# A change to a kernel

A Trainium2 kernel in raw Bass. Each change is traced through the code before it is run; then its result is given, and at the end why.

## The inputs

From the reference program:

~~~python
D_MODEL = 1024
BATCH = 1
SEQ = 256
DEPTH = 2
CHUNK = 64
Q_BLOCK = 128
MEM_LEN = 256
BRANCH_W = D_MODEL // 2
HEAD_DIM = 64
D_RNN = BRANCH_W
RNN_BLOCKS = 8
RNN_BLOCK_W = D_RNN // RNN_BLOCKS
CONV_W = 4
RG_C = 8.0
DSA_HEADS = BRANCH_W // HEAD_DIM
DSA_LATENT = 128
IDX_HEADS = 8
IDX_DIM = 64
TOPK_MAX = 256
FOX_HEADS = BRANCH_W // HEAD_DIM
MEM_HEADS = 4
MEM_HEAD_DIM = 128
NUM_BUCKETS = 32
MAX_DISTANCE = 128
D_FF = 2816
N_BRANCH = 3
EPS = 1e-6
NEG = -1e30
IN_SPLITS = (D_RNN, D_RNN,
             DSA_HEADS * HEAD_DIM, DSA_LATENT, IDX_HEADS * IDX_DIM, IDX_DIM, IDX_HEADS,
             FOX_HEADS * HEAD_DIM, FOX_HEADS * HEAD_DIM, FOX_HEADS * HEAD_DIM, FOX_HEADS,
             D_MODEL, D_MODEL, D_MODEL)
D_IN = sum(IN_SPLITS)
kernel_name = 'hybrid_chunk_causal_rglru_dsa_fox_block'
~~~

The reference program's inputs, by name, type and shape:

~~~text
x: float32 [1, 256, 1024]
mem: float32 [1, 256, 1024]
ffn1_norm: float32 [2, 1024]
ffn1_w_gu: float32 [2, 1024, 5632]
ffn1_w_down: float32 [2, 2816, 1024]
mix_norm: float32 [2, 1024]
w_in: float32 [2, 1024, 6864]
conv_w: float32 [2, 4, 512]
conv_b: float32 [2, 512]
rg_wa: float32 [2, 8, 64, 64]
rg_ba: float32 [2, 512]
rg_wx: float32 [2, 8, 64, 64]
rg_bx: float32 [2, 512]
rg_lambda: float32 [2, 512]
kv_norm: float32 [2, 128]
w_uk: float32 [2, 8, 64, 128]
w_uv: float32 [2, 8, 128, 64]
forget_bias: float32 [2, 8]
w_branch: float32 [2, 3, 512, 1024]
w_out: float32 [2, 1024, 1024]
xattn_norm: float32 [2, 1024]
mem_norm: float32 [2, 1024]
w_mq: float32 [2, 1024, 512]
w_mkv: float32 [2, 1024, 1024]
w_mo: float32 [2, 512, 1024]
ffn2_norm: float32 [2, 1024]
ffn2_w_gu: float32 [2, 1024, 5632]
ffn2_w_down: float32 [2, 2816, 1024]
t5_bias: float32 [32, 8]
final_norm: float32 [1024]
~~~

## The kernel

This version passes the check below. Parts that the changes do not touch are left out, as marked.

~~~python
from contextlib import ExitStack
import numpy as np
import concourse.bass as bass
from concourse import mybir
F32 = mybir.dt.float32
F32R = mybir.dt.float32r
ACT = mybir.ActivationFunctionType
ALU = mybir.AluOpType
AX_X = mybir.AxisListType.X
P = 128
SEQ = 256
D = 1024
KT = D // P
TT = SEQ // P
DEPTH = 2
D_FF = 2816
FT = D_FF // P
PAIRS = FT // 2
BW = 512
BT = BW // P
HD = 64
# ... lines 22 to 31 left out
UC = 2048
HALF = UC // 2
RING = 3
# ... lines 35 to 37 left out
T5_PAIR = 4
# ... lines 39 to 44 left out
SUMS_OF = (4, 4, 2, 4, 4, 4)
# ... lines 46 to 52 left out
IDX_SLOTS = 8
MEM_SLOTS = 4
def slot_of(k):
# ... lines 56 to 61 stand in the diff
        self.uses = [0, 0, 0, 0]
        self.job_of = {}
        self.sum_no = {}
        self.last_sums = []
        self.turn = 0
        for st, n in (("ffn1", 0), ("ffn2", 3)):
# ... lines 68 to 80 stand in the diff
        if bank is None:
            bank = self.turn = (self.turn + 1) % 4
        self.jobs[name] = len(self.jobs)
        self.bank[name], self.use[name] = bank, self.uses[bank]
        self.uses[bank] += 1
    def acc_job(self, name):
        self.jobs[name] = len(self.jobs)
    def unit(self, name):
        self.units[name] = len(self.units)
    def sum(self, name, last):
        if last:
            self.last_sums.append(name)
        else:
# ... lines 94 to 100 stand in the diff
            self.job((name, 0))
            self.job((name, 1))
            self.job_of[name] = (name, 1)
        else:
            self.job(name)
# ... lines 106 to 163 left out
PLAN = Plan()
UNITS = len(PLAN.units)
ROUNDS = UNITS // RING
JOBS = len(PLAN.jobs)
# ... lines 168 to 181 left out
def block_kernel(nc, t, out):
    ctx = ExitStack()
    with ctx:
        place = {}
        floor = 16512
        def at(name, shape, dtype=F32, over=None, skip=0):
            nbytes = 4 * int(np.prod(shape[1:]))
            if over is None:
                start = at.top
                at.top += (nbytes + 31) // 32 * 32
            else:
                start = place[over] + skip
            place[name] = start
            return nc.alloc_sbuf_tensor_at(name, shape, dtype, offset=start)
        at.top = floor
        raw = at("raw", [P, RING, UC])
# ... lines 198 to 206 stand in the diff
        fox_bias = at("fox_bias", [P, HEADS, SEQ], over="mem_x")
        mrg_lo = at("mrg_lo", [P, KT, SEQ], F32R, over="mem_x")
        xr = at("xr", [P, BT, SEQ + CONV_W])
# ... lines 210 to 218 left out
        o_hi0, o_lo0, o_hi1, o_lo1 = (at(name, [P, BT, SEQ], F32R) for name in ("o_hi0", "o_lo0", "o_hi1", "o_lo1"))
# ... lines 220 to 237 left out
        h_s = at("h_s", [P, 2, SEQ], over="lg")
        h_f = at("h_f", [P, 2, SEQ], over="lg", skip=2048)
        h_hi = at("h_hi", [P, 2, SEQ], F32R, over="pt")
# ... lines 241 to 246 stand in the diff
        f_l = at("f_l", [HEADS, SEQ], over="gate", skip=1024)
        f_cum = at("f_cum", [HEADS, SEQ], over="gate", skip=2048)
        ones8 = at("ones8", [HEADS, SEQ], over="gate", skip=3072)
        brow = at("brow", [HEADS, SEQ + P], over="gate")
        tab = at("tab", [HEADS, BUCKETS], over="gate", skip=2048)
# ... lines 252 to 280 left out
        work = ctx.enter_context(nc.psum_tensor("work", [P, 4, 512], F32))
        acc = ctx.enter_context(nc.psum_tensor("acc", [P, TT, D], F32))
        brow_dram = nc.dram_tensor("brow_dram", (HEADS, SEQ + P), F32)
        rows_dram = nc.dram_tensor("rows_dram", (HEADS, ROWS, SEQ + P), F32)
        cum_dram = nc.dram_tensor("cum_dram", (HEADS, SEQ), F32)
# ... lines 286 to 292 stand in the diff
        sum_used = sem("sum_used")
        bank_free = [sem(f"bank_free{b}") for b in range(4)]
        job_done = sem("job_done")
        acc_done = sem("acc_done")
        x_ready = sem("x_ready")
        x_in = [sem(f"x_in{tt}") for tt in range(TT)]
        gains_landed = sem("gains_landed")
        consts_landed = sem("consts_landed")
        params_landed = sem("params_landed")
# ... lines 302 to 308 stand in the diff
        consts_ready = sem("consts_ready")
        vec_ready = sem("vec_ready")
# ... lines 311 to 346 left out
        def wait_done(eng, l, name):
            eng.wait_ge(job_done, l * JOBS + PLAN.jobs[name] + 1)
        def wait_free(eng, l, name):
            b = PLAN.bank[name]
            eng.wait_ge(bank_free[b], l * PLAN.uses[b] + PLAN.use[name] + 1)
# ... lines 352 to 357 stand in the diff
                need[PLAN.bank[name]] = max(need.get(PLAN.bank[name], 0), PLAN.use[name] + 2)
            if free is not None:
                need[PLAN.bank[free]] = max(need.get(PLAN.bank[free], 0), PLAN.use[free] + 1)
            for b in sorted(need):
                eng.wait_ge(bank_free[b], l * PLAN.uses[b] + need[b])
        def bank_of(name):
            return bank_free[PLAN.bank[name]]
# ... lines 365 to 382 stand in the diff
                left()
# ... lines 384 to 390 stand in the diff
            eng.tensor_tensor(halves(w_lo, slot, kind, part), halves(raw, slot, kind, part),
                              halves(w_hi, slot, kind, part).bitcast(F32), ALU.subtract).then_inc(lo_ready, 1)
        def wait_sum(eng, l, name, more=0):
            eng.wait_ge(sum_used, l * PLAN.sums + more + PLAN.sum_no[name])
        def wait_left(eng, l, name):
            if name in PLAN.last_sums:
                eng.wait_ge(acc_done, l * 16 + 4 * (PLAN.last_sums.index(name) + 1))
            elif name in PLAN.sum_no:
                wait_sum(eng, l, name, 1)
            else:
                wait_done(eng, l, PLAN.job_of[name])
# ... lines 402 to 417 stand in the diff
            def load(l, u, src, dst=None):
                slot, turn, u0 = u
                sp.wait_ge(lo_ready, l * (2 * UNITS) + u0 * 2 + 2)
                sp.dma_start(dst if dst is not None else raw[:, slot, :], src).then_inc(landed[slot], 16)
            def cols(l, w, first, n, k0=0, kn=KT):
                return w[bass.ds(l, 1)].rearrange("o (k p) n -> p (o k) n", p=P)[:, k0:k0 + kn, first:first + n]
            def dst(u, kn, n=None):
                return raw[:, u[0], :].rearrange("p (k n) -> p k n", k=kn)
# ... lines 426 to 442 stand in the diff
            def branch(l, name, b, half):
                u = unit(name)
                src = t["w_branch"][bass.ds(l, 1), b].rearrange("o (k p) n -> p (o k) n", p=P)
                load(l, u, src[:, :, half * 512:half * 512 + 512], dst(u, BT))
# ... lines 447 to 455 left out
            for tt in range(TT):
                sp.dma_start(x[:, tt, :], t["x"][0].rearrange("(a p) d -> p a d", p=P)[:, tt, :]).then_inc(x_in[tt], 16)
# ... lines 458 to 507 left out
        def _(g):
# ... lines 509 to 523 left out
            def power(l, n, tt, diagonal=True):
                step = (SUMS_OF + SUMS_OF[:1])[n] // TT
                g.wait_ge(ssq_ready, l * SSQ + (sum(SUMS_OF[:n]) + step * (tt + 1)))
# ... lines 527 to 534 left out
                if diagonal:
                    g.drain()
                    e = g.tensor_scalar(diag[:, tt, :], ident[:], rstd[:, tt:tt + 1], None, ALU.mult)
                e.then_inc(rstd_ready, 1)
# ... lines 539 to 545 stand in the diff
             .then_inc(rows_stored, 16)
            g.wait_ge(rows_stored, 16)
# ... lines 548 to 557 left out
        def _(a):
            def squares(l, st):
                for b in range(2 * TT):
                    a.wait_ge(x_ready, l * 16 + (4 * st + b + 1))
# ... lines 562 to 568 left out
            def norm_his(l, n):
                a.wait_ge(gain_ready, l + 1)
                for k in range(KT):
                    norm_hi(l, n, k, act_hi, ("nt", n, k // 2))
            def copy_out(l, name, dst, src=None, scale=1.0):
# ... lines 574 to 616 stand in the diff
                    if j >= 2:
                        wait_evac(a, l, ("b" + kind[1] + "0", j % 2))
                    elif kind != "ga":
                        wait_evac(a, l, ("ba1" if kind == "gc" else "bc1", j % 2))
                    wait_done(a, l, name)
                    a.activation(gate[:, j % 2, :, :], ps2(name), ACT.Tanh, scale=0.5).then_inc(bank_of(name), 1)
                elif kind in ("qb", "qc", "kc"):
                    dst = {"qb": qb, "qc": qc, "kc": kc}[kind]
                    copy_out(l, name, dst[:, 2 * j:2 * j + 2, :])
                elif kind == "vc":
                    copy_out(l, name, vc[:, :, 256 * j:256 * j + 256])
                elif kind == "mk":
# ... lines 629 to 640 stand in the diff
            a.dma_start(tab[:], t["t5_bias"].rearrange("b h -> h b"), allow_slow_non_contiguous=True).then_inc(consts_landed, 16)
            a.dma_start(fb[:], t["forget_bias"].rearrange("l h -> h l"), allow_slow_non_contiguous=True).then_inc(consts_landed, 16)
            with a.Fori(0, DEPTH) as l:
# ... lines 644 to 646 left out
                first_split(l, 1)
                first_split(l, 2)
# ... lines 649 to 655 stand in the diff
                for j in range(2):
                    wait_done(a, l, f"gr{j}")
                    a.activation(gr[:, 2 * j:2 * j + 2, :], ps2(f"gr{j}"), ACT.Gelu_apprx_tanh)\
                     .then_inc(bank_of(f"gr{j}"), 1)
# ... lines 660 to 662 left out
                a.activation(ki[HD:P, :], ps("ki")[0:HD, 0:SEQ], ACT.Copy).then_inc(bank_of("ki"), 1)
# ... lines 664 to 671 left out
                for i in range(IDX_SLOTS):
                    blk, h, base, m = slot_of(i)
# ... lines 674 to 723 left out
                for s in range(STREAM + 3):
# ... lines 725 to 729 left out
                    if 0 <= s - 2 < STREAM:
                        k = s - 2
                        blk, h, base, m = slot_of(k)
# ... lines 733 to 740 left out
                    if 8 <= s - 3 < STREAM:
                        k = s - 3
                        blk, h, base, m = slot_of(k)
# ... lines 744 to 759 left out
                                 ps(("ql", k))[:, 0:2 * P].rearrange("p (h t) -> p h t", h=2))
# ... lines 761 to 823 left out
        def _(v):
            def norm_lo(l, n, k, hi, lo, name, order):
                if k % 2 == 0:
                    v.wait_ge(act_hi_ready, l * 40 + (order * 8 + k + 2))
# ... lines 828 to 834 stand in the diff
            def residual(l, st, scale):
                for b in range(2 * TT):
                    cols = slice((b % 2) * 512, (b % 2) * 512 + 512)
                    v.wait_ge(acc_done, l * 16 + (4 * st + b + 1))
# ... lines 839 to 872 stand in the diff
                    for half in range(2):
                        g2 = gate[:, half, :, :]
                        m2 = merged[:, 4 * j + 2 * half:4 * j + 2 * half + 2, :]
                        wait_done(v, l, (name, half))
                        if kind == "ba":
                            wait_evac(v, l, f"ga{2 * j + half}")
                            v.scalar_tensor_tensor(out=m2, in0=g2, scalar=1.0, in1=ps2((name, half)), op0=ALU.add,
                                                   op1=ALU.mult).then_inc(bank_of((name, half)), 1)
                            continue
                        wait_evac(v, l, f"g{kind[1]}{2 * j + half}")
# ... lines 883 to 886 left out
                        e.then_inc(bank_of((name, half)), 1)
# ... lines 888 to 897 left out
            with v.Fori(0, DEPTH) as l:
# ... lines 899 to 903 left out
                for c in (1, 2):
                    for part in range(2):
                        split_lo(v, l, (c, 0, c), part)
# ... lines 907 to 913 stand in the diff
                v.tensor_copy(nat[:], ps("nat")[:, 0:TT * NAT].rearrange("p (a n) -> p a n", a=TT))\
                 .then_inc(bank_of("nat"), 1)
                splits(v, split_lo, l, "misc")
# ... lines 917 to 919 left out
                for tt in range(TT):
                    v.scalar_tensor_tensor(out=c_nat[:, tt, :], in0=nat[:, tt, HEADS:HEADS + LAT], scalar=rstd[:, tt:tt + 1],
                                           in1=kvg[:], op0=ALU.mult,
                                           op1=ALU.mult).then_inc(c_ready, 1)
# ... lines 924 to 926 left out
                v.tensor_copy(ch[:, 7, :], ps("chan")[:, 7 * BT:8 * BT]).then_inc(bank_of("chan"), 1)
                wait_evac(v, l, "xr0")
# ... lines 929 to 941 left out
                for i in range(IDX_SLOTS):
                    blk, h, base, m = slot_of(i)
# ... lines 944 to 1008 left out
                for s in range(STREAM + 3):
                    if s < STREAM:
                        blk, h, base, m = slot_of(s)
# ... lines 1012 to 1039 left out
                    if 8 <= s - 3 < STREAM:
                        k = s - 3
                        blk, h, base, m = slot_of(k)
                        v.wait_ge(o_part, l * 20 + k + 1)
                        dst = (slice(base, base + HD), slice(m, m + 2), slice(blk * P, blk * P + P))
# ... lines 1045 to 1054 left out
                    if 2 <= s < 10:
                        k = s - 2
                        blk, h, base, m = slot_of(k)
                        v.wait_ge(o_part, l * 20 + k + 1)
                        dst = (slice(base, base + HD), slice(m, m + 2), slice(blk * P, blk * P + P))
# ... lines 1060 to 1112 left out
                for s in range(MEM_SLOTS):
                    v.wait_ge(o_part, l * 20 + 16 + s + 1)
                    dst = (slice(0, P), slice(2 * (s // 2), 2 * (s // 2) + 2), slice((s % 2) * P, (s % 2) * P + P))
                    v.tensor_tensor(o_lo[0][dst], ps(("mpv", s))[:, 0:2 * P].rearrange("p (h t) -> p h t", h=2),
                                    o_hi[0][dst].bitcast(F32), ALU.subtract).then_inc(bank_of(("mpv", s)), 1)
# ... lines 1118 to 1125 left out
            for tt in range(TT):
                v.wait_ge(rstd_ready, DEPTH * 12 + tt + 1)
                v.scalar_tensor_tensor(out=final_out[:, tt, :], in0=x[:, tt, :], scalar=rstd[:, tt:tt + 1],
                                       in1=final_gain[:], op0=ALU.mult, op1=ALU.mult).then_inc(out_ready, 1)
        @block.tensor
        def _(pe):
            def ready(l, u, part=1):
                slot, turn, u0 = u
                pe.wait_ge(lo_ready, l * (2 * UNITS) + u0 * 2 + (part + 1 + 2 * RING))
            def rows_over_rms(l, name, k, tt, src):
                return pe.matmul(ps2(name)[:, k % 2, tt * P:tt * P + P], src[:, tt, k * P:(k + 1) * P], diag[:, tt, :],
# ... lines 1137 to 1147 stand in the diff
            def columns(l, u, name, col, width, out_ps, x_hi, x_lo, kn, wait_k=None, last=True):
                slot = u[0]
                for k in range(kn):
# ... lines 1151 to 1157 stand in the diff
                                       start=(k == 0 and n == 0), stop=(k == kn - 1 and n == 2))
                return mm
            def two_tiles(l, name, col=0, x_hi=act_hi, x_lo=act_lo, kn=KT, job=None, wait_k=None, needs=()):
                job = job or name
                u = unit(name)
                wait_jobs(pe, l, needs, job)
                for m in range(2):
                    mm = columns(l, u, job, col + m * P, P, ps2(job)[:, m, :], x_hi, x_lo, kn,
                                 wait_k if m == 0 else None)
                mm.then_inc(job_done, 1)
            def rows(l, u, out_ps, cols, x_hi, x_lo):
                slot = u[0]
# ... lines 1170 to 1181 left out
            def sum_unit(l, u, a_hi, a_lo, k0, first, last, kk_wait=None):
                slot = u[0]
                def group(kk, tt, nh):
                    for n, (xx, ww) in enumerate(((a_hi, w_hi), (a_hi, w_lo), (a_lo, w_hi))):
                        mm = pe.matmul(acc[:, tt, nh * 512:nh * 512 + 512], xx[:, k0 + kk, tt * P:tt * P + P],
                                       ww[:, slot, kk * D + nh * 512:kk * D + nh * 512 + 512],
                                       start=(first and kk == 0 and n == 0), stop=(last and kk == 1 and n == 2),
                                       skip_group_check=True)
                    return mm
                if last:
                    ready(l, u)
                    if kk_wait:
                        kk_wait(1)
                    for tt in range(TT):
                        for nh in range(2):
                            for kk in range(2):
                                mm = group(kk, tt, nh)
                            mm.then_inc(acc_done, 1)
                else:
                    for kk in range(2):
                        ready(l, u, kk)
                        if kk_wait:
                            kk_wait(kk)
                        for tt in range(TT):
                            for nh in range(2):
# ... lines 1207 to 1236 stand in the diff
                    o = {"a": 0, "b": 0, "c": 1}[kind[1]]
                    if kind == "ba":
# ... lines 1239 to 1249 left out
            for b in range(4):
                pe.sem_inc(bank_free[b], 1)
            pe.sem_inc(lo_ready, 2 * RING)
            for tt in range(TT):
                pe.wait_ge(x_in[tt], 16)
                pe.sem_inc(x_ready, 2)
            pe.wait_ge(consts_ready, 1)
            pe.wait_ge(gains_landed, 5 * 16)
            pe.transpose(work[:, 0, 0:80], gains_in[:], ident[0:80, 0:80]).then_inc(setup_pe, 1)
            pe.wait_ge(vec_ready, 1)
            with pe.Fori(0, DEPTH) as l:
                transposes(l, 0)
# ... lines 1262 to 1268 stand in the diff
                wait_free(pe, l, "nat")
                rows(l, u, lambda tt: ps("nat")[:, tt * NAT:tt * NAT + NAT], (HD, MISC), act_hi, act_lo)\
                    .then_inc(job_done, 1)
                wait_free(pe, l, "chan")
                pe.wait_ge(params_landed, l * 192 + 192)
                pe.matmul(ps("chan")[:, 0:8 * BT], chan_in[:], ident[0:8 * BT, 0:8 * BT], start=True, stop=True)\
                  .then_inc(job_done, 1)
                two_tiles(l, "qi0")
                two_tiles(l, "qi1")
                for i in range(IDX_SLOTS):
                    blk, h, base, m = slot_of(i)
# ... lines 1280 to 1284 left out
                    mm.then_inc(job_done, 1)
                    if i == 3:
# ... lines 1287 to 1290 left out
                        mm.then_inc(job_done, 1)
# ... lines 1292 to 1312 left out
                for s in range(STREAM + 3):
# ... lines 1314 to 1323 left out
                    if 0 <= s - 2 < STREAM:
                        k = s - 2
                        blk, h, base, m = slot_of(k)
# ... lines 1327 to 1337 left out
                    if 8 <= s - 3 < STREAM:
                        k = s - 3
                        blk, h, base, m = slot_of(k)
# ... lines 1341 to 1345 left out
                    if s < STREAM:
                        blk, h, base, m = slot_of(s)
# ... lines 1348 to 1356 left out
                        mm.then_inc(job_done, 1)
                    if 8 <= s + 1 < STREAM:
                        k = s + 1
                        blk, h, base, m = slot_of(k)
                        wait_jobs(pe, l, ["qb0", "qb1"], ("ql", k))
                        for j in range(2):
                            mm = pe.matmul(ps(("ql", k))[:, j * P:j * P + P], w_uk[base:base + HD, m + j, :],
                                           qb[base:base + HD, m + j, blk * P:blk * P + P], start=True, stop=True)
                        mm.then_inc(job_done, 1)
                    if 13 <= s < 17:
# ... lines 1367 to 1371 left out
                        mm.then_inc(job_done, 1)
# ... lines 1373 to 1375 left out
                for j in range(4):
                    sum_unit(l, unit(f"out{j}"), mrg_hi, mrg_lo, 2 * j, j == 0, j == 3,
# ... lines 1378 to 1384 stand in the diff
                    for j in range(2):
                        h = 2 * (s // 2) + j
                        mm = pe.matmul(mem_logits(s)[:, j, :], mem_q[:, h, (s % 2) * P:(s % 2) * P + P],
                                       mem_k[:, h, :], start=True, stop=True)
                    mm.then_inc(job_done, 1)
                for j in range(2):
                    v_unit(l, f"mv{j}", mem_hi, mem_lo)
                    for s in (2 * j, 2 * j + 1):
# ... lines 1393 to 1398 left out
                        mm.then_inc(job_done, 1)
# ... lines 1400 to 1407 left out
                for j in range(2):
                    sum_unit(l, unit(f"mo{j}"), o_hi[0], o_lo[0], 2 * j, j == 0, j == 1,
                             lambda kk, j=j: wait_jobs(pe, l, [("mpv", 2 * j), ("mpv", 2 * j + 1)]))
# ... lines 1411 to 1429 left out
~~~

## The check

Each version is built for the chip and then run in the instruction-level simulator with its race detector on. The run must end, and the outputs must be finite and agree with the reference within bounds. A version can fail by a data race, a semaphore race, a deadlock, NaN or inf, wrong values, a read of memory that it has not written, or a refusal by the build. The simulator fills memory that was never written with NaN and refuses most reads of bytes that still belong to an earlier tile.

## Change 1, to the kernel above

~~~diff
--- before.py
+++ after.py
@@ -56,6 +56,13 @@
     blk, pr = (k % 8) // 4, k % 4
     h = HEAD_PAIRS[pr][0]
     return blk, h, HD * (h % 2), h // 2
+FFN_ORDER = [("tile", 0)]
+for _i in range(PAIRS - 2):
+    FFN_ORDER += [("tile", 2 * _i + 1), ("tile", 2 * _i + 2), ("down", _i)]
+FFN_ORDER += [("tile", FT - 3), ("tile", FT - 2), ("tile", FT - 1), ("down", PAIRS - 2), ("down", PAIRS - 1)]
+FFN_LOOP = PAIRS - 4
+UP_LOADS = [sum(FFN_ORDER[e][0] == "tile" for e in range(c, RING * PAIRS, RING)) for c in range(RING)]
+assert len(FFN_ORDER) == RING * PAIRS
 class Plan:
     def __init__(self):
         self.units, self.jobs, self.bank, self.use = {}, {}, {}, {}
@@ -68,13 +75,14 @@
             if st == "ffn2":
                 self.mix()
             self.norm(n)
-            for i in range(PAIRS):
-                for c in range(RING):
-                    self.units[(st, i, c)] = len(self.units)
-                self.job((st, 2 * i), 0)
-                self.job((st, 2 * i + 1), 1)
-                self.job_of[(st, i, 0)], self.job_of[(st, i, 1)] = (st, 2 * i), (st, 2 * i + 1)
-                self.sum((st, i, 2), i == PAIRS - 1)
+            for at, (kind, no) in enumerate(FFN_ORDER):
+                self.units[(st, at)] = len(self.units)
+                if kind == "tile":
+                    for g in range(2):
+                        self.job((st, no, g), 2 * (no % 2) + g)
+                    self.job_of[(st, at)] = (st, no, 1)
+                else:
+                    self.sum((st, at), at == len(FFN_ORDER) - 1)
         assert len(self.units) % RING == 0
         self.sums = len(self.sum_no)
     def job(self, name, bank=None):
@@ -94,7 +102,7 @@
             self.sum_no[name] = len(self.sum_no)
     def norm(self, n):
         for j in range(4):
-            self.job(("nt", n, j), j)
+            self.acc_job(("nt", n, j))
     def w_unit(self, name):
         self.unit(name)
         if name[0] == "b":
@@ -198,9 +206,9 @@
         w_hi = at("w_hi", [P, RING, UC], F32R)
         w_lo = at("w_lo", [P, RING, UC], F32R)
         x = at("x", [P, TT, D])
-        act_hi = at("act_hi", [P, KT, SEQ], F32R)
-        act_lo = at("act_lo", [P, KT, SEQ], F32R)
-        junk = at("junk", [P, 2 * TT, 512], over="act_hi")
+        act = at("act", [P, 2, KT, SEQ], F32R)
+        act_hi, act_lo = act[:, 0, :, :], act[:, 1, :, :]
+        junk = at("junk", [P, 2 * TT, 512], over="act")
         mem_x = at("mem_x", [P, TT, D])
         rg_i = at("rg_i", [P, BT, SEQ], over="mem_x")
         rg_a = at("rg_a", [P, BT, SEQ], over="mem_x", skip=4096)
@@ -241,6 +249,9 @@
         h_lo = at("h_lo", [P, 2, SEQ], F32R, over="pt", skip=2048)
         ql = at("ql", [P, 2, 2, P])
         ol = at("ol", [P, 2, 2, P])
+        gu_s = at("gu_s", [P, 2, 2, SEQ], over="ql")
+        last_hi = at("last_hi", [P, 2, SEQ], F32R, over="o_hi0")
+        last_lo = at("last_lo", [P, 2, SEQ], F32R, over="o_hi0", skip=2048)
         mem_pt = (pt, at("mem_pt", [P, 2, 2, 2, P], over="ql"))
         gate = at("gate", [P, 2, 2, SEQ])
         f_z = at("f_z", [HEADS, SEQ], over="gate")
@@ -286,7 +297,7 @@
         def sem(name):
             return ctx.enter_context(nc.semaphore(name))
         landed = [sem(f"landed{c}") for c in range(RING)]
-        up_landed = [sem(f"up_landed{c}") for c in range(2)]
+        up_landed = [sem(f"up_landed{c}") for c in range(RING)]
         misc_landed = sem("misc_landed")
         hi_ready = sem("hi_ready")
         lo_ready = sem("lo_ready")
@@ -302,7 +313,10 @@
         ssq_ready = sem("ssq_ready")
         rstd_ready = sem("rstd_ready")
         act_hi_ready = sem("act_hi_ready")
+        nt_evacuated = sem("nt_evacuated")
+        cross_ready = sem("cross_ready")
         silu_ready = sem("silu_ready")
+        h_f_ready = sem("h_f_ready")
         h_hi_ready = sem("h_hi_ready")
         h_lo_ready = sem("h_lo_ready")
         gain_ready = sem("gain_ready")
@@ -352,6 +366,8 @@
         def wait_evac(eng, l, name):
             b = PLAN.bank[name]
             eng.wait_ge(bank_free[b], l * PLAN.uses[b] + PLAN.use[name] + 2)
+        def wait_nt(eng, l, n, j):
+            eng.wait_ge(nt_evacuated, l * 16 + (4 * n + j + 1))
         def wait_jobs(eng, l, evacuated, free=None):
             need = {}
             for name in evacuated:
@@ -365,18 +381,21 @@
         def ps(name):
             return work[:, PLAN.bank[name], :]
         def ps2(name):
+            if name[0] == "nt":
+                return acc2(name[2])
             return work[:, PLAN.bank[name], :].rearrange("p (a b) -> p a b", a=2)
-        def mem_logits(s):
+        def acc2(s):
             return acc[:, s // 2, 512 * (s % 2):512 * (s % 2) + 512].rearrange("p (a b) -> p a b", a=2)
+        mem_logits = acc2
         def halves(tile, slot, u, part):
             if u == "misc":
                 return tile[:, slot, :].rearrange("p (k n) -> p k n", k=KT)[:, 4 * part:4 * part + 4, 0:MISC]
             return tile[:, slot, HALF * part:HALF * (part + 1)]
-        def split_hi(eng, l, u, part, left, misc=False, pair=None):
+        def split_hi(eng, l, u, part, left, misc=False, up=None):
             slot, turn, u0 = u
             if part == 0:
-                if pair is not None:
-                    eng.wait_ge(up_landed[slot], (l * (2 * PAIRS) + pair + 1) * 16)
+                if up is not None:
+                    eng.wait_ge(up_landed[slot], (l * (2 * UP_LOADS[slot]) + up + 1) * 16)
                 eng.wait_ge(landed[slot], (l * ROUNDS + turn + 1) * 16)
                 if misc:
                     eng.wait_ge(misc_landed, l * 32 + 32)
@@ -384,7 +403,7 @@
             kind = "misc" if misc else None
             eng.activation(halves(w_hi, slot, kind, part), halves(raw, slot, kind, part), ACT.Copy)\
                .then_inc(hi_ready, 1)
-        def split_lo(eng, l, u, part, left=None, misc=False, pair=None):
+        def split_lo(eng, l, u, part, left=None, misc=False, up=None):
             slot, turn, u0 = u
             eng.wait_ge(hi_ready, l * (2 * UNITS) + u0 * 2 + part + 1)
             kind = "misc" if misc else None
@@ -402,16 +421,28 @@
         def unit(name):
             u = PLAN.units[name]
             return u % RING, u // RING, u
-        def ffn_unit(st, i, c):
-            base = PLAN.units[(st, 0, 0)]
-            return c, i + base // RING, i * RING + (base + c)
+        def ffn_unit(st, at, i=0):
+            base = PLAN.units[(st, 0)]
+            return at % RING, i + (base + at) // RING, i * RING + (base + at)
+        def up_of(st, at, i=0):
+            if FFN_ORDER[at][0] == "down":
+                return None
+            earlier = sum(FFN_ORDER[e][0] == "tile" for e in range(at % RING, at, RING))
+            return i + (earlier + UP_LOADS[at % RING] * (st == "ffn2"))
+        def wait_tile(eng, l, st, no, i=0):
+            eng.wait_ge(job_done, l * JOBS + i * 4 + (PLAN.jobs[(st, no, 1)] + 1))
+        def wait_tile_bank(eng, l, st, no, g, more, i=0):
+            b = PLAN.bank[(st, no, g)]
+            eng.wait_ge(bank_free[b], l * PLAN.uses[b] + i + (PLAN.use[(st, no, g)] + more))
+        def tile_no(st, no):
+            return FT * (st == "ffn2") + no
         def splits(eng, split, l, name, parts=(0, 1)):
             u = PLAN.units[name] + RING
             misc = u == PLAN.units["misc"]
-            first = PLAN.units[("ffn2", 0, 0)]
-            pair = PAIRS if u in (first, first + 1) else None
+            first = PLAN.units[("ffn2", 0)]
+            up = up_of("ffn2", u - first) if first <= u < first + RING else None
             for part in parts:
-                split(eng, l, (u % RING, u // RING, u), part, lambda: wait_left(eng, l, name), misc, pair)
+                split(eng, l, (u % RING, u // RING, u), part, lambda: wait_left(eng, l, name), misc, up)
         block = ctx.enter_context(nc.Block())
         @block.sync
         def _(sp):
@@ -426,17 +457,23 @@
             def ffn(l, st, w_gu, w_down):
                 gu = w_gu[bass.ds(l, 1)].rearrange("o (k p) (g n) -> p (o k) g n", p=P, g=2)
                 dn = w_down[bass.ds(l, 1)].rearrange("o (f p) n -> p (o f) n", p=P)
-                def pair(i):
-                    for c in range(2):
-                        u = ffn_unit(st, i, c)
-                        d = raw[:, c, :].rearrange("p (k g n) -> p k g n", k=KT, g=2)
-                        load(l, u, gu[:, :, 0, bass.ds(i * (2 * P) + c * P, P)], d[:, :, 0, :])
-                        sp.dma_start(d[:, :, 1, :], gu[:, :, 1, bass.ds(i * (2 * P) + c * P, P)])\
-                          .then_inc(up_landed[c], 16)
-                    u = ffn_unit(st, i, 2)
-                    load(l, u, dn[:, bass.ds(i * 2, 2), :], dst(u, 2))
-                with sp.Fori(0, PAIRS) as i:
-                    pair(i)
+                def step(at, i=0):
+                    u = ffn_unit(st, at, i)
+                    kind, no = FFN_ORDER[at]
+                    if kind == "tile":
+                        d = raw[:, u[0], :].rearrange("p (k g n) -> p k g n", k=KT, g=2)
+                        load(l, u, gu[:, :, 0, bass.ds(i * (2 * P) + no * P, P)], d[:, :, 0, :])
+                        sp.dma_start(d[:, :, 1, :], gu[:, :, 1, bass.ds(i * (2 * P) + no * P, P)])\
+                          .then_inc(up_landed[u[0]], 16)
+                    else:
+                        load(l, u, dn[:, bass.ds(i * 2 + 2 * no, 2), :], dst(u, 2))
+                for at in range(4):
+                    step(at)
+                with sp.Fori(0, FFN_LOOP) as i:
+                    for at in range(4, 7):
+                        step(at, i)
+                for at in range(4 + RING * FFN_LOOP, RING * PAIRS):
+                    step(at)
             def w_in(l, name, col):
                 u = unit(name)
                 load(l, u, cols(l, t["w_in"], col, 256), dst(u, KT))
@@ -539,7 +576,7 @@
             for tt in range(TT):
                 power(0, 0, tt)
             g.wait_ge(brow_ready, 1)
-            g.wait_ge(job_done, PLAN.jobs[("ffn1", 2 * T5_PAIR)] + 1)
+            g.wait_ge(job_done, PLAN.jobs[("ffn1", 2 * T5_PAIR, 1)] + 1)
             g.dma_start(brow_dram[:, :], brow[:]).then_inc(brow_stored, 16)
             g.wait_ge(brow_stored, 16)
             g.dma_start(rows_dram[:, :, :], brow_dram[:, :].unsqueeze(1).to_broadcast([HEADS, ROWS, SEQ + P]))\
@@ -574,43 +611,61 @@
                 wait_done(a, l, name)
                 a.activation(dst, ps2(name) if src is None else src, ACT.Copy, scale=scale).then_inc(bank_of(name), 1)
             def ffn(l, st):
-                def hidden(i, c):
-                    f = PLAN.jobs[(st, 0)]
-                    a.wait_ge(job_done, l * JOBS + i * 2 + (f + c + 1))
-                    a.activation(h_s[:, c, :], work[:, c, 0:SEQ], ACT.Silu).then_inc(silu_ready, 1)
-                def hidden_hi(i, c):
-                    b = PLAN.use[(st, c)]
-                    a.wait_ge(bank_free[c], l * PLAN.uses[c] + i + (b + 2))
-                    if not (isinstance(i, int) and i == 0):
-                        wait_sum(a, l, (st, 0, 2), i)
-                    a.activation(h_hi[:, c, :], h_f[:, c, :], ACT.Copy).then_inc(h_hi_ready, 1)
-                def pair(i, last):
-                    def nxt(c, part):
-                        if not last:
-                            def left():
-                                if c < 2:
-                                    a.wait_ge(job_done, l * JOBS + i * 2 + (PLAN.jobs[(st, 0)] + c + 1))
-                                else:
-                                    wait_sum(a, l, (st, 0, 2), i + 1)
-                            split_hi(a, l, ffn_unit(st, i + 1, c), part, left,
-                                     pair=i + (1 + PAIRS * (st == "ffn2")) if c < 2 else None)
-                        elif st == "ffn1" and c < 2:
-                            split_hi(a, l, (c, PLAN.units["xr0"] // RING, PLAN.units["xr0"] + c), part,
-                                     lambda: wait_left(a, l, (st, i, c)))
-                    hidden(i, 0)
-                    nxt(0, 0)
-                    hidden_hi(i, 0)
-                    nxt(0, 1)
-                    hidden(i, 1)
-                    hidden_hi(i, 1)
-                    nxt(1, 0)
-                    nxt(1, 1)
-                    nxt(2, 0)
-                    nxt(2, 1)
-                pair(0, False)
-                with a.Fori(1, PAIRS - 1) as i:
-                    pair(i, False)
-                pair(PAIRS - 1, True)
+                def gated(no, i=0):
+                    c = no % 2
+                    wait_tile(a, l, st, no, i)
+                    for g in range(2):
+                        a.activation(gu_s[:, c, g, :], work[:, 2 * c + g, SEQ:2 * SEQ], ACT.Copy).then_inc(cross_ready, 1)
+                def silu(no, i=0):
+                    c = no % 2
+                    wait_tile_bank(a, l, st, no, 0, 2, i)
+                    a.activation(h_s[:, c, :], gu_s[:, c, 0, :], ACT.Silu).then_inc(silu_ready, 1)
+                def h_high(no, i=0, dst=h_hi):
+                    c = no % 2
+                    a.wait_ge(h_f_ready, l * (2 * FT) + i * 2 + (tile_no(st, no) + 1))
+                    a.activation(dst[:, c, :], h_f[:, c, :], ACT.Copy).then_inc(h_hi_ready, 1)
+                def nxt(at, part, i=0):
+                    kind, no = FFN_ORDER[at]
+                    def left():
+                        if kind == "tile":
+                            wait_tile(a, l, st, no, i)
+                        else:
+                            wait_sum(a, l, (st, at), i + 1)
+                    split_hi(a, l, ffn_unit(st, at + RING, i), part, left, up=up_of(st, at + RING, i))
+                def tile(at, i=0, high=True):
+                    no = FFN_ORDER[at][1]
+                    gated(no, i)
+                    nxt(at, 0, i)
+                    silu(no, i)
+                    nxt(at, 1, i)
+                    if high:
+                        h_high(no, i)
+                def triple(n, i=0):
+                    at = 1 + RING * n
+                    tile(at, i)
+                    tile(at + 1, i, False)
+                    wait_sum(a, l, (st, at + 2), i + 1)
+                    h_high(2 * n + 2, i)
+                    for part in range(2):
+                        nxt(at + 2, part, i)
+                tile(0)
+                triple(0)
+                with a.Fori(0, FFN_LOOP) as i:
+                    triple(1, i)
+                triple(PAIRS - 3)
+                at = RING * PAIRS - 5
+                tile(at)
+                gated(FT - 2)
+                nxt(at + 1, 0)
+                silu(FT - 2)
+                nxt(at + 1, 1)
+                h_high(FT - 2, dst=last_hi)
+                gated(FT - 1)
+                silu(FT - 1)
+                h_high(FT - 1, dst=last_hi)
+                if st == "ffn1":
+                    splits(a, split_hi, l, (st, at + 2))
+                    splits(a, split_hi, l, (st, at + 3))
             def filler(l, name):
                 kind, j = name[:2], int(name[2])
                 if kind[0] == "g" and kind != "gr":
@@ -629,12 +684,12 @@
                     copy_out(l, name, mem_k[:, 2 * j:2 * j + 2, :])
             def first_split(l, c):
                 def left():
-                    if c < 2:
-                        a.wait_ge(bank_free[c], l * PLAN.uses[c] + 1)
+                    if c == 0:
+                        a.wait_ge(bank_free[3], l * PLAN.uses[3] + 1)
                     else:
                         a.wait_ge(x_ready, l * 16 + 4)
                 for part in range(2):
-                    split_hi(a, l, (c, 0, c), part, left, pair=0 if c < 2 else None)
+                    split_hi(a, l, (c, 0, c), part, left, up=up_of("ffn1", c))
             for n, name in enumerate(("ffn1_norm", "mix_norm", "xattn_norm", "ffn2_norm", "mem_norm")):
                 a.dma_start(gains_in[16 * n:16 * n + 16, :], t[name].rearrange("l (k p) -> (l k) p", p=P))\
                  .then_inc(gains_landed, 16)
@@ -649,7 +704,7 @@
                 ffn(l, "ffn1")
                 squares(l, 1)
                 norm_his(l, 1)
-                splits(a, split_hi, l, ("ffn1", PAIRS - 1, 2))
+                splits(a, split_hi, l, ("ffn1", RING * PAIRS - 1))
                 for j in range(2):
                     copy_out(l, f"xr{j}", xr[:, 2 * j:2 * j + 2, CONV_W - 1:CONV_W - 1 + SEQ])
                     splits(a, split_hi, l, f"xr{j}")
@@ -828,7 +883,7 @@
                 e = v.scalar_tensor_tensor(out=lo[:, k, :], in0=ps2(name)[:, k % 2, :], scalar=gain[:, n, k:k + 1],
                                            in1=hi[:, k, :].bitcast(F32), op0=ALU.mult, op1=ALU.subtract)
                 if k % 2:
-                    e.then_inc(bank_of(name), 1)
+                    e.then_inc(nt_evacuated if name[0] == "nt" else bank_of(name), 1)
             def norm_los(l, n, order):
                 for k in range(KT):
                     norm_lo(l, n, k, act_hi, act_lo, ("nt", n, k // 2), order)
@@ -839,34 +894,57 @@
                     v.scalar_tensor_tensor(out=x[:, b // 2, cols], in0=acc[:, b // 2, cols], scalar=scale,
                                            in1=x[:, b // 2, cols], op0=ALU.mult, op1=ALU.add).then_inc(x_ready, 1)
             def ffn(l, st):
-                def hidden(i, c):
-                    v.wait_ge(silu_ready, l * (2 * FT) + i * 2 + (FT * (st == "ffn2") + c + 1))
-                    v.tensor_tensor(h_f[:, c, :], h_s[:, c, :], work[:, c, SEQ:2 * SEQ], ALU.mult)\
-                     .then_inc(bank_free[c], 1)
-                def hidden_lo(i, c):
-                    v.wait_ge(h_hi_ready, l * (2 * FT) + i * 2 + (FT * (st == "ffn2") + c + 1))
-                    v.tensor_tensor(h_lo[:, c, :], h_f[:, c, :], h_hi[:, c, :].bitcast(F32), ALU.subtract)\
+                def added(no, i=0):
+                    c = no % 2
+                    for g in range(2):
+                        v.wait_ge(cross_ready, l * (4 * FT) + i * 4 + (2 * tile_no(st, no) + g + 1))
+                        v.tensor_tensor(gu_s[:, c, g, :], gu_s[:, c, g, :], work[:, 2 * c + g, 0:SEQ], ALU.add)\
+                         .then_inc(bank_free[2 * c + g], 1)
+                def product(no, i=0):
+                    c = no % 2
+                    v.drain()
+                    v.wait_ge(silu_ready, l * (2 * FT) + i * 2 + (tile_no(st, no) + 1))
+                    v.tensor_tensor(h_f[:, c, :], h_s[:, c, :], gu_s[:, c, 1, :], ALU.mult).then_inc(h_f_ready, 1)
+                def h_low(no, i=0, hi=h_hi, lo=h_lo):
+                    c = no % 2
+                    v.wait_ge(h_hi_ready, l * (2 * FT) + i * 2 + (tile_no(st, no) + 1))
+                    v.tensor_tensor(lo[:, c, :], h_f[:, c, :], hi[:, c, :].bitcast(F32), ALU.subtract)\
                      .then_inc(h_lo_ready, 1)
-                def pair(i, last):
-                    def nxt(c, part):
-                        if not last:
-                            split_lo(v, l, ffn_unit(st, i + 1, c), part)
-                        elif st == "ffn1" and c < 2:
-                            split_lo(v, l, (c, PLAN.units["xr0"] // RING, PLAN.units["xr0"] + c), part)
-                    hidden(i, 0)
-                    nxt(0, 0)
-                    hidden_lo(i, 0)
-                    nxt(0, 1)
-                    hidden(i, 1)
-                    hidden_lo(i, 1)
-                    nxt(1, 0)
-                    nxt(1, 1)
-                    nxt(2, 0)
-                    nxt(2, 1)
-                pair(0, False)
-                with v.Fori(1, PAIRS - 1) as i:
-                    pair(i, False)
-                pair(PAIRS - 1, True)
+                def nxt(at, part, i=0):
+                    split_lo(v, l, ffn_unit(st, at + RING, i), part)
+                def tile(at, i=0, low=True):
+                    no = FFN_ORDER[at][1]
+                    added(no, i)
+                    nxt(at, 0, i)
+                    product(no, i)
+                    nxt(at, 1, i)
+                    if low:
+                        h_low(no, i)
+                def triple(n, i=0):
+                    at = 1 + RING * n
+                    tile(at, i)
+                    tile(at + 1, i, False)
+                    h_low(2 * n + 2, i)
+                    for part in range(2):
+                        nxt(at + 2, part, i)
+                tile(0)
+                triple(0)
+                with v.Fori(0, FFN_LOOP) as i:
+                    triple(1, i)
+                triple(PAIRS - 3)
+                at = RING * PAIRS - 5
+                tile(at)
+                added(FT - 2)
+                nxt(at + 1, 0)
+                product(FT - 2)
+                nxt(at + 1, 1)
+                h_low(FT - 2, hi=last_hi, lo=last_lo)
+                added(FT - 1)
+                product(FT - 1)
+                h_low(FT - 1, hi=last_hi, lo=last_lo)
+                if st == "ffn1":
+                    splits(v, split_lo, l, (st, at + 2))
+                    splits(v, split_lo, l, (st, at + 3))
             def filler(l, name):
                 kind, j = name[:2], int(name[2])
                 if kind[0] == "b":
@@ -907,7 +985,7 @@
                 ffn(l, "ffn1")
                 residual(l, 0, 0.5)
                 norm_los(l, 1, 1)
-                splits(v, split_lo, l, ("ffn1", PAIRS - 1, 2))
+                splits(v, split_lo, l, ("ffn1", RING * PAIRS - 1))
                 for name in ("xr0", "xr1", "gr0", "gr1"):
                     splits(v, split_lo, l, name)
                 wait_done(v, l, "nat")
@@ -1137,11 +1215,11 @@
                                  start=True, stop=True)
             def transposes(l, n):
                 place = (0, 1, 4, 5)[n]
-                for j in range(4):
-                    wait_free(pe, l, ("nt", n, j))
                 for tt in range(TT):
                     pe.wait_ge(rstd_ready, l * 12 + (2 * place + tt + 1))
                     for k in range(KT):
+                        if tt == 0 and k == KT // 2:
+                            pe.wait_ge(x_ready, l * 16 + (4 * n + 4))
                         mm = rows_over_rms(l, ("nt", n, k // 2), k, tt, x)
                         if tt == TT - 1 and k % 2:
                             mm.then_inc(job_done, 1)
@@ -1151,7 +1229,7 @@
                     if k % (kn // 2) == 0:
                         ready(l, u, k // (kn // 2))
                     if wait_k is not None and k % 2 == 0:
-                        wait_evac(pe, l, (wait_k[0], wait_k[1], k // 2))
+                        wait_nt(pe, l, wait_k, k // 2)
                     first = k * (UC // kn) + col
                     for n, (xx, ww) in enumerate(((x_hi, w_hi), (x_hi, w_lo), (x_lo, w_hi))):
                         mm = pe.matmul(out_ps, ww[:, slot, first:first + width], xx[:, k, :],
@@ -1207,30 +1285,45 @@
                                 mm = group(kk, tt, nh)
                     mm.then_inc(sum_used, 1)
             def ffn(l, st, n):
-                def pair(i, first, last):
-                    for c in range(2):
-                        u = ffn_unit(st, i, c)
-                        b = PLAN.use[(st, c)]
-                        pe.wait_ge(bank_free[c], l * PLAN.uses[c] + i + (b + 1))
-                        for k in range(KT):
-                            if k % 4 == 0:
-                                ready(l, u, k // 4)
-                            if first and c == 0 and k % 2 == 0:
-                                wait_evac(pe, l, ("nt", n, k // 2))
-                            for g in range(2):
-                                at_w = k * 256 + g * P
-                                for q, (xx, ww) in enumerate(((act_hi, w_hi), (act_hi, w_lo), (act_lo, w_hi))):
-                                    mm = pe.matmul(work[:, c, g * SEQ:g * SEQ + SEQ], ww[:, c, at_w:at_w + P],
-                                                   xx[:, k, :], start=(k == 0 and q == 0 and g == 0),
-                                                   stop=(k == KT - 1 and q == 2), skip_group_check=True)
-                        mm.then_inc(job_done, 1)
-                    def hidden(kk):
-                        pe.wait_ge(h_lo_ready, l * (2 * FT) + i * 2 + (FT * (st == "ffn2") + kk + 1))
-                    sum_unit(l, ffn_unit(st, i, 2), h_hi, h_lo, 0, first, last, hidden)
-                pair(0, True, False)
-                with pe.Fori(1, PAIRS - 1) as i:
-                    pair(i, False, False)
-                pair(PAIRS - 1, False, True)
+                def gate_up(at, i=0):
+                    u = ffn_unit(st, at, i)
+                    no, slot = FFN_ORDER[at][1], u[0]
+                    c = no % 2
+                    for g in range(2):
+                        wait_tile_bank(pe, l, st, no, g, 1, i)
+                    for k in range(KT):
+                        if k % 4 == 0:
+                            ready(l, u, k // 4)
+                        if at == 0 and k % 2 == 0:
+                            wait_nt(pe, l, n, k // 2)
+                        for g in range(2):
+                            at_w = k * 256 + g * P
+                            pe.matmul(work[:, 2 * c + g, :], w_hi[:, slot, at_w:at_w + P], act[:, :, k, :],
+                                      start=(k == 0), stop=False, skip_group_check=True)
+                            mm = pe.matmul(work[:, 2 * c + g, 0:SEQ], w_lo[:, slot, at_w:at_w + P], act_hi[:, k, :],
+                                           start=False, stop=(k == KT - 1), skip_group_check=True)
+                            if k == KT - 1:
+                                mm.then_inc(job_done, 1)
+                def down(at, i=0, hi=h_hi, lo=h_lo):
+                    no = FFN_ORDER[at][1]
+                    def operand(kk):
+                        pe.wait_ge(h_lo_ready, l * (2 * FT) + i * 2 + (tile_no(st, 2 * no) + kk + 1))
+                    sum_unit(l, ffn_unit(st, at, i), hi, lo, 0, at == 3, at == RING * PAIRS - 1, operand)
+                for at in range(3):
+                    gate_up(at)
+                down(3)
+                with pe.Fori(0, FFN_LOOP) as i:
+                    gate_up(4, i)
+                    gate_up(5, i)
+                    down(6, i)
+                at = 4 + RING * FFN_LOOP
+                gate_up(at)
+                gate_up(at + 1)
+                down(at + 2)
+                for e in range(3):
+                    gate_up(at + 3 + e)
+                down(at + 6)
+                down(at + 7, hi=last_hi, lo=last_lo)
             def filler(l, name):
                 kind, j = name[:2], int(name[2])
                 if kind[0] == "b":
@@ -1262,7 +1355,7 @@
                 ffn(l, "ffn1", 0)
                 transposes(l, 1)
                 for n, name in enumerate(("xr0", "xr1", "gr0", "gr1")):
-                    two_tiles(l, name, wait_k=("nt", 1) if n == 0 else None)
+                    two_tiles(l, name, wait_k=1 if n == 0 else None)
                 u = unit("misc")
                 wait_free(pe, l, "ki")
                 columns(l, u, "ki", 0, P, ps("ki")[:, 0:SEQ], act_hi, act_lo, KT).then_inc(job_done, 1)
@@ -1378,7 +1471,7 @@
                              lambda kk, j=j: pe.wait_ge(mrg_ready, l * 4 + j + 1))
                 filler(l, "mk1")
                 transposes(l, 2)
-                two_tiles(l, "mq0", wait_k=("nt", 2))
+                two_tiles(l, "mq0", wait_k=2)
                 two_tiles(l, "mq1")
                 for s in range(MEM_SLOTS):
                     wait_jobs(pe, l, [f"mk{s // 2}", f"mq{s // 2}"])
~~~

### Trace

1. Hunks in order.
 - FFN_ORDER, FFN_LOOP and UP_LOADS are new. Plan makes units `(st, at)`, two jobs per tile in banks `2 * (no % 2) + g`, and `nt` jobs without a work bank.
 - `act` joins act_hi and act_lo. `gu_s` lies over ql, `last_hi`/`last_lo` over o_hi0.
 - up_landed gets a third semaphore. nt_evacuated, cross_ready and h_f_ready are new.
 - `ps2` sends `nt` to acc. `split_hi` takes `up`. Index helpers are added.
 - SP loads, ACT, DVE and PE ffn are rewritten. `transposes` swaps bank waits for an x_ready wait.

2. The order list. PAIRS=11, FT=22. Position 0 is tile 0. Positions 3n+1, 3n+2, 3n+3 are tiles 2n+1, 2n+2 and down n, for n=0..8. Positions 28..32 are tiles 19, 20, 21 and downs 9, 10. That is 1+27+5=33, so the assert holds. FFN_LOOP=7 covers 4..24 on SP and PE, which resume at 25. ACT and DVE run triple(0), triple(1,i) for i=0..6, then triple(8). All queues visit the same units.

3. Is the up_landed count right on slot 2 and at position 30? Slot 0 holds tiles at 0 and 30 (2), slot 1 at 1..28 (10), slot 2 at 2..29 (10). `up_of(7, i)` gives i+2, because 1 and 4 come first. `up_of(30)` gives 1, the second load. For ffn2 the slot's count is added, and per layer `2 * UP_LOADS[slot]`. The first ffn2 units get their value in `splits`, and ffn1's through `first_split`. Counts agree.

4. The split order must be unit order, since hi_ready is a count. ACT: tile(0) splits 3, triple(0) 4,5,6, and so on; triple(8) 28,29,30; tile(28) 31; position 29 gives 32; the two `splits` give 33 and 34, and 35 follows the norm. DVE mirrors this. The slot's old reader is awaited by `wait_tile` or `wait_sum(a, l, (st, at), i + 1)`.

5. `first_split` at l=1. Slot 0 was last read by tile 21 (position 30), whose second job is bank 3's last use in a layer; `bank_free[3] >= uses+1` comes after it. Slots 1 and 2 held downs 9 and 10; x_ready 20 means the whole ffn2 residual, which needs both downs. Closed.

6. Tile counts. A trip has two tiles, four jobs, and one use of each bank: `i * 4` on job_done, `i` on bank_free, `i * 4` on cross_ready, `i * 2` on silu, h_f, h_hi and h_lo. At tile 5 (i=1, at=4, no=3) cross_ready waits for 4+6+1=11 and 12; tile 5 makes increments 11 and 12. bank_free starts at 1, so `more=1` means free and `more=2` evacuated.

7. The arithmetic of gate_up. `act[:, :, k, :]` is 2 by 256 columns, a moving size of 512 and one 2 KiB bank. The bank gets w_hi·x_hi in its first half and w_hi·x_lo in its second; w_lo·x_hi adds to the first half. Only k=0's first matmul has `start`, and it covers the bank, so no partial sum loses its bits. `added` sums the halves: the old three products. The second half never receives `stop=True`; the Trainium skill says last_mm has no observable effect on hardware (PSUM page), and `skip_group_check=True` stands there. The 3-D moving pattern against a flat 512 output depends on the builder.

8. Do ACT and DVE collide in a bank? ACT copies bank 2c, then 2c+1, after both jobs are done. DVE's `added` for g waits 2·tile+g+1, so it may read 2c while ACT reads 2c+1: different banks. PE rewrites a bank only after bank_free. DVE takes one PSUM input. No collision.

9. gu_s reuse. Silu waits bank_free[2c], from DVE's in-place add. `product` reads half 1, written by DVE itself two or more instructions earlier; `v.drain()` precedes it. ACT's `gated(no+2)` follows `h_high(no)`, which waits h_f_ready(no), hence product(no). That covers h_s too.

10. h_f reuse. product(no+2) waits silu(no+2), which ACT issues after h_high(no), and DVE has seen h_hi_ready(no) in h_low(no). DVE's own read by h_low is behind the drain.

11. h_hi reuse. Down n reads tiles 2n and 2n+1. ACT waits sum n before h_high(2n+2), and tile 2n+3 follows that wait. Tile 19 rewrites column 1 after down 8 is awaited. Tiles 20 and 21 go to last_hi while down 9 still reads h_hi. Down 10 reads last_hi/last_lo with h_lo_ready 22. Bytes: last_hi 2048 at 0, last_lo 2048 at 2048, inside o_hi0's 4096. gu_s takes 4096 over ql plus ol, 2048 each, the span mem_pt already takes. Printed readers of o_hi0 (the `mo` sums and mpv subtraction) precede ffn2 tiles in PE order. Whether other tiles overlay o_hi0 is in omitted lines.

12. Deadlock? ACT in triple(n) waits sum n; PE's down n needs h_lo 2n+1, made by DVE in tile(3n+1), and unit 3n+3, split at the end of triple(n-1). PE's gate_up of tile 2n+2 needs banks of tile 2n, freed earlier by `added`. DVE's nxt part 0 needs ACT's split, issued before ACT's silu wait. At the end `splits` waits sum 9, whose operands came before. No cycle.

13. `nt` in acc. Banks 0 and 1 are written first, after rstd for tt=0, which rests on x_ready blocks 0 and 1, so DVE has read those banks. Before k=4 PE waits `4 * n + 4`; the start value 4 plus 4 per residual makes that residual n-1 complete. Evacuation is counted 4 per norm, 16 per layer. gate_up(0), xr0 and mq0 wait all four j, so the first down, out sums and mem_logits come later. DVE's norm_lo waits for both of ACT's columns in a bank, so the two do not read one bank together.

14. Lost waits: the `wait_free` on `nt` guarded work banks that the transposes no longer write. The omitted norm_hi body takes the name; if it uses wait_done and ps2, it follows. The junk area covers 8192 bytes of act, the old act_hi span; squares follow acc_done, hence every gate_up read.

15. Weighing. No printed line yields a fault. The riskiest access is PE's transpose into acc banks 2 and 3 while the residual may still read; `pe.wait_ge(x_ready, l * 16 + (4 * n + 4))` closes it. What remains is the builder's view of the 3-D moving operand and omitted overlays. The forecast is a pass.

Verdict before the run: it passes the check (chance of passing: 80 in 100).

### Result

The version passed the check. It also gave the right result on a Trainium2 chip.

## Why change 1 passed

A near version failed with a semaphore race:

~~~text
SemaphoreRace: Activation (I-9316) waits for semaphore $103 up_landed0 >= 16, which can be met by SP (I-160) (incremented it to 16) and also by SP (I-186) (incremented it to 32): on hardware the wait may pass after either.
~~~

From that version to this one:

~~~diff
--- before.py
+++ after.py
@@ -62,4 +62,5 @@
 FFN_ORDER += [("tile", FT - 3), ("tile", FT - 2), ("tile", FT - 1), ("down", PAIRS - 2), ("down", PAIRS - 1)]
 FFN_LOOP = PAIRS - 4
+UP_LOADS = [sum(FFN_ORDER[e][0] == "tile" for e in range(c, RING * PAIRS, RING)) for c in range(RING)]
 assert len(FFN_ORDER) == RING * PAIRS
 class Plan:
@@ -297,5 +298,5 @@
             return ctx.enter_context(nc.semaphore(name))
         landed = [sem(f"landed{c}") for c in range(RING)]
-        up_landed = [sem(f"up_landed{c}") for c in range(2)]
+        up_landed = [sem(f"up_landed{c}") for c in range(RING)]
         misc_landed = sem("misc_landed")
         hi_ready = sem("hi_ready")
@@ -395,5 +396,5 @@
             if part == 0:
                 if up is not None:
-                    eng.wait_ge(up_landed[up[0]], (l * (2 * PAIRS) + up[1] + 1) * 16)
+                    eng.wait_ge(up_landed[slot], (l * (2 * UP_LOADS[slot]) + up + 1) * 16)
                 eng.wait_ge(landed[slot], (l * ROUNDS + turn + 1) * 16)
                 if misc:
@@ -425,6 +426,8 @@
             return at % RING, i + (base + at) // RING, i * RING + (base + at)
         def up_of(st, at, i=0):
-            kind, no = FFN_ORDER[at]
-            return (no % 2, i + (no // 2 + PAIRS * (st == "ffn2"))) if kind == "tile" else None
+            if FFN_ORDER[at][0] == "down":
+                return None
+            earlier = sum(FFN_ORDER[e][0] == "tile" for e in range(at % RING, at, RING))
+            return i + (earlier + UP_LOADS[at % RING] * (st == "ffn2"))
         def wait_tile(eng, l, st, no, i=0):
             eng.wait_ge(job_done, l * JOBS + i * 4 + (PLAN.jobs[(st, no, 1)] + 1))
@@ -462,5 +465,5 @@
                         load(l, u, gu[:, :, 0, bass.ds(i * (2 * P) + no * P, P)], d[:, :, 0, :])
                         sp.dma_start(d[:, :, 1, :], gu[:, :, 1, bass.ds(i * (2 * P) + no * P, P)])\
-                          .then_inc(up_landed[no % 2], 16)
+                          .then_inc(up_landed[u[0]], 16)
                     else:
                         load(l, u, dn[:, bass.ds(i * 2 + 2 * no, 2), :], dst(u, 2))
@@ -900,6 +903,6 @@
                 def product(no, i=0):
                     c = no % 2
+                    v.drain()
                     v.wait_ge(silu_ready, l * (2 * FT) + i * 2 + (tile_no(st, no) + 1))
-                    v.drain()
                     v.tensor_tensor(h_f[:, c, :], h_s[:, c, :], gu_s[:, c, 1, :], ALU.mult).then_inc(h_f_ready, 1)
                 def h_low(no, i=0, hi=h_hi, lo=h_lo):
~~~

The place most likely to break is the arrival count for the up half of each gate-and-up tile load. Tiles 0, 1 and 2 go to slots 0, 1 and 2. SP may issue all three at once: `sp.wait_ge(lo_ready, l * (2 * UNITS) + u0 * 2 + 2)` asks for 2, 4 and 6, and PE presets lo_ready to 6.

The near version used `up_landed[no % 2]`, so tiles 0 and 2 shared up_landed0 while both were in flight. That matches the message: the wait for 16 could be met by I-160 or I-186, likely the DMAs of tiles 0 and 2.

This version uses `.then_inc(up_landed[u[0]], 16)`. The next load into slot 0 asks lo_ready for 8, which needs both halves of unit 0 split, and that split comes after ACT's up_landed wait. So no second increment can come before the first wait. The wait values match: `UP_LOADS` is 2, 10 and 10.

The deciding rule is in the message; the Trainium skill's DMA page agrees: one semaphore per in-flight slot, since two in-flight DMAs can jointly fill a count. The near version's effect on a chip is not run.

The trace in hindsight. The forecast was right. Step 3 came nearest: it recounted 2, 10 and 10 loads and the ffn2 offsets correctly. It tested only counts and indices, and did not ask whether a second increment could arrive before the first wait; the lo_ready wait in `load` closes that and went unquoted. Step 15 instead ranked the acc transpose as riskiest; its quoted wait does hold.

The result settles step 7's doubt over the 3-D moving operand and the second half without `stop=True`. Step 11's doubt about other overlays of o_hi0 and step 14's about the `norm_hi` body rested on left-out lines; the run found no fault there.

To carry over. When loads are reassigned among ring slots, check for each DMA semaphore that the next increment is held back until the previous wait has passed or until the increments which that wait counts have arrived, as well as that the totals agree; a semaphore keyed by tile parity can fail this when two tiles of one parity sit in different slots.
